# A change to a kernel

A Trainium2 kernel in Tile. Each change is traced through the code before it is run; then its result is given, and at the end why.

## The inputs

From the reference program:

~~~python
D_MODEL = 1024
BATCH = 1
SEQ = 1024
DEPTH = 1
DEC_BATCH = 8
DEC_SEQ = 1
PAST_LEN = 512
PAGE_SIZE = 128
D_MIX = D_MODEL
HEAD_DIM = 64
D_NSA = D_MIX // 2
N_HEADS = D_NSA // HEAD_DIM
N_KV = 2
GROUP = N_HEADS // N_KV
D_KV = 2 * N_KV * HEAD_DIM
CMP_BLOCK = 64
N_SELECT = 16
WINDOW = 512
Q_BLOCK = 64
D_POOL = D_MIX // 4
POOL_WINDOWS = (2, 4, 8, 16)
N_POOL_GROUPS = 4
POOL_GROUP_DIM = D_POOL // N_POOL_GROUPS
POOL_MAX = 16
D_GMLP = D_MIX - D_NSA - D_POOL
N_GMLP_GROUPS = 4
GMLP_GROUP_DIM = D_GMLP // N_GMLP_GROUPS
CHUNK = 128
D_IN = 2 * D_NSA + 3 * D_KV + 3 * N_HEADS + 2 * D_POOL + 3 * D_GMLP
EPS = 1e-6
NEG_INF = -1e30
SEL_FORCED = 1e4
SEL_INVALID = -1e4
kernel_name = 'hymba_nsa_pool_gmlp_step'
_first_inputs = setup_inputs
_narrow_inputs = setup_inputs
~~~

The reference program's inputs, by name, type and shape:

~~~text
x_prompt: float32 [1, 1024, 1024]
x_sample: float32 [8, 1, 1024]
cache_kv_cmp: float32 [1, 40, 128, 2, 2, 64]
cache_kv_sel: float32 [1, 40, 128, 2, 2, 64]
cache_kv_win: float32 [1, 8, 512, 2, 2, 64]
state_pool: float32 [1, 8, 15, 256]
page_table: int32 [8, 4]
norm_pre: float32 [1, 1024]
w_in: float32 [1, 1024, 3096]
cmp_pe: float32 [1, 2, 64, 64]
cmp_w1: float32 [1, 2, 64, 64]
cmp_w2: float32 [1, 2, 64, 64]
pool_w: float32 [1, 4, 64, 64]
pool_scale: float32 [1, 256]
gmlp_norm: float32 [1, 256]
gmlp_ws: float32 [1, 4, 128, 128]
gmlp_bs: float32 [1, 4, 128]
w_out: float32 [1, 1024, 1024]
norm_post: float32 [1, 1024]
~~~

## The kernel

This version passes the check below. Parts that the changes do not touch are left out, as marked.

~~~python
from contextlib import ExitStack
from inspect import isgeneratorfunction
import numpy as np
import concourse.bass as bass
import concourse.tile as tile
from concourse import mybir
from concourse._compat import with_exitstack
F32 = mybir.dt.float32
F16 = mybir.dt.float16
I32 = mybir.dt.int32
AF = mybir.ActivationFunctionType
ALU = mybir.AluOpType
AX = mybir.AxisListType
NT = 1032
CH = 344
NEG = -1e30
EPS = 1e-6
SLOTS = [(k, g) for g in range(4) for k in range(2)]
(G_KSK, G_KWK, G_KSV, G_KWV, G_Q, G_KCK, G_KCV, G_ZC0, G_U0, G_ZC1, G_U1,
 G_PIN0, G_ZB0, G_PIN1, G_ZB1, G_V0, G_ZA) = (0, 1, 2, 3, 4, 8, 9, 10, 11, 12, 13, 14, 15, 16, 17, 18, 19)
# ... lines 21 to 25 left out
    o = 0
    for name, n in items:
        table[name] = (o, n)
        o += n
    return o
NCT = _lay(CT, [("ts", 1024), ("tw", 640)])
NCP = _lay(CP, [("tc", 128), ("mc", 128), ("sl", 8), ("bm", 8),
                ("cnt", 32), ("qsc", 4)])
# ... lines 34 to 40 stand in the diff
    nc = tc.nc
    V, S, G, Y = nc.vector, nc.scalar, nc.gpsimd, nc.sync
    PS = bass.MemoryType.PSUM
    fp = ctx.enter_context(tc.tile_pool(name="fp", bufs=2, space=PS))
    sp = ctx.enter_context(tc.tile_pool(name="sp", bufs=2, space=PS))
    op = ctx.enter_context(tc.tile_pool(name="op", bufs=2, space=PS))
    C = tc.alloc_tile_pool(name="C", bufs=1, side="left")
    W = tc.alloc_tile_pool(name="W", bufs=1, side="left")
    X = tc.alloc_tile_pool(name="X", bufs=1, side="left")
    RW = tc.alloc_tile_pool(name="RW", bufs=1, side="right")
    D = tc.alloc_tile_pool(name="D", bufs=1, side="right")
    ctx.enter_context(tc.manual_schedule())
    def mm(out, l, r, st, en):
        nc.tensor.matmul(out, lhsT=l, rhs=r, start=st, stop=en)
    bg = []
    posts = []
    hold = {}
# ... lines 58 to 63 left out
    def run_post(p):
        r = p() if p is not None else None
        if r is not None:
            bg.append(r)
# ... lines 68 to 70 left out
                next(r)
            except StopIteration:
                bg.remove(r)
    def flush():
        while posts:
            run_post(posts.pop(0))
    def need(*keys):
        n = 0
# ... lines 79 to 84 stand in the diff
    now = [0.0]
    pool = [0.0]
    def later(us):
        pool[0] = max(pool[0], now[0]) + us
        return pool[0]
    def until(t):
        while now[0] < t:
            yield
    def busy(n=1):
        return "attn" in hold and live[0] + n > 5
    def grab(n=1):
        live[0] += n
    def wait(*keys):
        while any(k not in hold for k in keys):
            yield 0, None
    def settle():
        n = 0
        flush()
# ... lines 103 to 108 stand in the diff
        r = next(gen, None)
        if r is None:
            return None
        flush()
        if r[1] is not None:
            posts.append(r[1])
        now[0] += r[0]
        return r[0]
# ... lines 117 to 127 left out
    kl = [C.tile([128, NT], F16, name=f"kl{b}") for b in range(2)]
    vn = [C.tile([128, 18, 128], F16, name=f"vn{b}") for b in range(2)]
    mxg = C.tile([128, 2, 2, NT], F16, name="mxg")
# ... lines 131 to 142 left out
    vnd = C.tile([128, 2, 8], F32, name="vnd")
    wpl = C.tile([128, 2, 256], F16, name="wpl")
    one1 = C.tile([128, 128], F32, name="one1")
    oda = C.tile([128, 64], F32, name="oda")
    psc2 = C.tile([128, 2], F32, name="psc2")
    R = X.tile([128, NT], F32, name="R")
    xh = [X.tile([128, NT], F16, name=f"xh{k}") for k in range(8)]
    xl = [X.tile([128, NT], F16, name=f"xl{k}") for k in range(8)]
    cet = D.tile([128, NCE], F32, name="cet")
    ssq = D.tile([128, 8], F32, name="ssq")
    nhalf32 = D.tile([128, 32], F32, name="nhalf32")
# ... lines 154 to 165 left out
    def ccd(name):
        o, n = CD[name]
        return cdt[:, o:o + n]
    def cce(name):
        o, n = CE[name]
        return cet[:, o:o + n]
    def t32(name, shape=None, dt=F32):
        return W.tile(shape or [128, NT], dt, tag="t32", name=name, bufs=5)
    pet = pett.rearrange("p (r c) -> p r c", r=2)
    bst = bstt.rearrange("p (f i) -> p f i", f=2)
    w1b = [swl[:, :, 0:128], swl[:, :, 128:256]]
    w2k = swl[:, :, 256:512]
    w2v = swl[:, :, 512:576]
# ... lines 179 to 185 stand in the diff
        else:
            raw = RW.tile([128, 8, 128], F32, tag="raw", name=f"raw{gi}", bufs=1)
        if gi == "vg":
            Y.dma_start(raw, A["wvg"][:, :, 0:128])
            rg = D.tile([128, 8, 24], F32, name="rawg")
            Y.dma_start(rg, A["wvg"][:, :, 128:152])
# ... lines 192 to 198 stand in the diff
        raws[gi] = raw
    def split_w(gi):
        raw = raws.pop(gi)
        if gi == "vg":
            ws = D.tile([128, 2, 8, 152], F16, tag="vs", name="wsvg", bufs=1)
            parts = ((raw[0], 0, 128), (raw[1], 128, 152))
        else:
# ... lines 206 to 217 stand in the diff
            if "attn" in hold:
                later(3.8)
                G.tensor_scalar(r, r, 64.0, None, ALU.mult)
                G.tensor_tensor(ws[:, 1, :, a:b], r, ws[:, 0, :, a:b], ALU.subtract)
            else:
                V.scalar_tensor_tensor(ws[:, 1, :, a:b], r, 64.0, ws[:, 0, :, a:b], ALU.mult, ALU.subtract)
        wsp[gi] = ws
    def hilo(hi, lo, src):
        S.activation(hi, src, AF.Copy)
# ... lines 227 to 233 stand in the diff
        g = ccd("gpre")[:, k:k + 1]
        S.activation(xh[k], x, AF.Copy, scale=g)
# ... lines 236 to 249 stand in the diff
        if n not in pgv:
            pgv[n] = Y.value_load(ptt[0:1, n:n + 1], min_val=0, max_val=39)
        return bass.ds(pgv[n], 1)
    draw = {}
    def load_cmp(b):
        t = D.tile([128, 2, 512], F32, tag="draw", name=f"cr{b}", bufs=2)
        for j in range(4):
            Y.dma_start(t[:, :, j * 128:(j + 1) * 128],
                        A["ccmp"][page(b, j)].rearrange("o p (r c) -> (o p) r c", r=2))
        draw["c", b] = t
    def load_kv(kv, b):
        t = D.tile([128, 2, 512], F32, tag="draw", name=f"{kv}r{b}", bufs=2)
        for j in range(4):
            Y.dma_start(t[:, 0, j * 128:(j + 1) * 128],
                        A["csel" + kv][page(b, j)].rearrange("o p c -> (o p) c"))
        Y.dma_start(t[:, 1], A["cwin" + kv][b])
        draw[kv, b] = t
    dloads = [("c", b) for b in range(8)] + [("k", b) for b in range(8)] + [("v", b) for b in range(8)]
    def nxt_load():
        if dloads:
            kind, b = dloads.pop(0)
            if kind == "c":
                load_cmp(b)
            else:
                load_kv(kind, b)
    def dhl(name):
        return D.tile([128, 2, 1024], F16, tag="dhl", name=name, bufs=2)
    def small_w():
        for o, n, dst in ((0, 832, swl), (832, 256, wpl)):
            r = D.tile([128, n], F32, tag="draw", name=f"swr{o}", bufs=2)
            Y.dma_start(r, A["sw"][:, o:o + n])
            S.activation(dst[:, 0], r, AF.Copy, scale=64.0)
            V.scalar_tensor_tensor(dst[:, 1], r, 64.0, dst[:, 0], ALU.mult, ALU.subtract)
        r2 = D.tile([128, 4, 128], F32, tag="draw", name="swr2", bufs=2)
        Y.dma_start(r2, A["sw"][:, 1088:1600].rearrange("p (g i) -> p g i", g=4))
        V.tensor_tensor(r2, r2, cce("tril").unsqueeze(1).to_broadcast([128, 4, 128]), ALU.mult)
        r2f = r2.rearrange("p g i -> p (g i)")
# ... lines 287 to 295 stand in the diff
    V.memset(nhalf, -0.5)
    V.memset(nhalf32, -0.5)
    V.memset(one1, 1.0)
    split_w(G_KSK)
    pa = [sp.tile([128, 1024], F32, tag="s", name=f"pa{i}") for i in range(2)]
    pf = [fp.tile([128, 512], F32, tag="f", name=f"pf{i}") for i in range(2)]
    def t_mms(ps, ws, c, k, st, en):
        c0 = c * CH
        mm(ps, ws[:, 0, k], xh[k][:, c0:c0 + CH], st, False)
        mm(ps, ws[:, 0, k], xl[k][:, c0:c0 + CH], False, False)
        mm(ps, ws[:, 1, k], xh[k][:, c0:c0 + CH], False, en)
# ... lines 307 to 365 stand in the diff
    Y.dma_start(bstt, A["cx"][:, 384:640])
    V.tensor_scalar(rsn, rst, -1.0 / 64, None, ALU.mult)
    V.tensor_scalar(rsh, rst, 1.0 / 128, None, ALU.mult)
    V.tensor_scalar(rsc, rst, 2.0 ** -17, None, ALU.mult)
    V.tensor_scalar(psc2, ccd("psc"), 1.0 / 128, None, ALU.mult)
    def evac(t, ps, c, scale):
        c0 = c * CH
        V.scalar_tensor_tensor(t[:, c0:c0 + CH], ps, scale, R[:, c0:c0 + CH], ALU.mult, ALU.mult)
    def post_k(b, t):
        G.dma_start(A[("o_ks", "o_kw")[b]][0], t)
        kh = t32(f"kh{b}", [128, NT], F16)
        S.activation(kh, t, AF.Copy)
        V.tensor_tensor(kl[b], t, kh, ALU.subtract)
# ... lines 379 to 381 left out
        V.tensor_copy(knw[b][:, 0], kh[:, 1024:NT])
        V.tensor_copy(knw[b][:, 1], kl[b][:, 1024:NT])
    def post_v(b, t):
        G.dma_start(A[("o_ks", "o_kw")[b]][1], t)
        vh = D.tile([128, 2, 1152], F16, tag="vs", name=f"vh{b}", bufs=1)
        G.memset(vh[:, :, NT:1152], 0.0)
        hilo(vh[:, 0, :NT], vh[:, 1, :NT], t)
        Y.dma_start_transpose(out=vn[b], in_=vh.rearrange("p a c -> p (a c)"))
    def post_q(g, t):
        tv = t[:, 0:1024].rearrange("p (i c) -> p i c", c=128)
        for k in range(2):
            a = k * 64
            S.activation(qa[a:a + 64, :, 2 * g + k], tv[a:a + 64], AF.Copy)
        V.tensor_copy(qd32[:, g], t[:, 1024:NT])
        for k in range(2):
            a, b = k * 64, 64 - k * 64
            V.tensor_tensor(qa[b:b + 64, :, 2 * g + k], tv[a:a + 64], qa[a:a + 64, :, 2 * g + k], ALU.subtract)
    for gg, b in ((g0, 0), (g1, 1)):
        t = t32(f"tk{b}")
# ... lines 401 to 409 stand in the diff
        if gi in nxt:
            split_w(nxt[gi])
        if gi in nx2:
            load_w(nx2[gi])
    def tgroup(gi, scale, post, pre=None):
        while busy(2):
            yield 0, None
        grab()
        prefetch(gi)
        ws = wsp[gi]
        t = t32(f"t{gi}")
        for c in range(3):
            if c == 0 and pre is not None:
                evac(t, pre, c, scale)
                continue
            ps = fp.tile([128, 512], F32, tag="f", name=f"ps{gi}_{c}")[:, :CH]
            for k in range(8):
                t_mms(ps, ws, c, k, k == 0, k == 7)
            def done(c=c, ps=ps):
                evac(t, ps, c, scale)
                if c == 2:
                    return post(t)
            yield 3.5, done
    def compress(jobs, nm, fin):
        ps = sp.tile([128, 1024], F32, tag="s", name=f"cps{nm}")
# ... lines 435 to 439 left out
        def done():
            th = D.tile([128, 1024], F32, tag="th", name=f"th{nm}", bufs=1)
            S.activation(th, ps, AF.Tanh, scale=1.0 / 128)
            V.scalar_tensor_tensor(th, th, 1.0, ps, ALU.add, ALU.mult)
            for q, (r, hl, c0, dst) in enumerate(jobs):
                V.tensor_reduce(dst, th[:, q * 512:q * 512 + 512].rearrange("p (n c) -> p n c", c=64), AX.X, ALU.add)
# ... lines 446 to 448 left out
    def add_pe(b):
        x = draw["c", b]
# ... lines 451 to 453 left out
    def prep(kind, b):
        x = draw.pop((kind, b))
        hl = dhl(f"{kind}h{b}")
        xf = x.rearrange("p r c -> p (r c)")
        S.activation(hl[:, 0], xf, AF.Copy)
        (G if kind in PARAM["gp"] else V).tensor_tensor(hl[:, 1], xf, hl[:, 0], ALU.subtract)
        chl[kind, b] = hl
        nxt_load()
    def dec_cmp():
        add_pe(0)
        add_pe(1)
        prep("c", 0)
        yield 0, None
        for b in range(8):
            if b < 6:
                add_pe(b + 2)
            if b < 7:
                prep("c", b + 1)
            hl = chl.pop(("c", b))
            yield compress([(r, hl, r * 512, ms[:, r, b * 8:b * 8 + 8]) for r in range(2)], f"d{b}", f"cd{b}")
    kchl = {}
    def post_kc(r, t):
        G.dma_start(A["o_kc"][r], t)
        x = t32(f"xk{r}", [128, 1024])
        V.tensor_tensor(x.rearrange("p (n c) -> p n c", c=64), t[:, 0:1024].rearrange("p (n c) -> p n c", c=64),
                        pet[:, r].unsqueeze(1).to_broadcast([128, 16, 64]), ALU.add)
        hl = t32(f"kch{r}", [128, 2, 1024], F16)
        hilo(hl[:, 0], hl[:, 1], x)
        kchl[r] = hl
    def prompt_cmp():
# ... lines 484 to 487 left out
        for r in range(2):
            S.activation(mph[:, r, 0], mp[:, r], AF.Copy, scale=2.0 ** -7)
            V.scalar_tensor_tensor(mph[:, r, 1], mp[:, r], 2.0 ** -7, mph[:, r, 0], ALU.mult, ALU.subtract)
# ... lines 491 to 497 left out
        ps = op.tile([128, 512], F32, tag="o", name="kcps")
# ... lines 499 to 509 left out
        def done():
            kf = kca.rearrange("p h k n -> p h (k n)")
            S.activation(kf[:, 0], ps[:, 0:32], AF.Copy, scale=2.0 ** -12)
            V.memset(kf[:, 1], 0.0)
            for k in range(2):
                r, c = slice(k * 64, k * 64 + 64), slice(k * 16, k * 16 + 16)
                V.scalar_tensor_tensor(kf[r, 1, c], ps[r, c], 2.0 ** -12, kf[r, 0, c], ALU.mult, ALU.subtract)
            vc = D.tile([128, 64], F32, name="vc")
            S.activation(vc, o2, AF.Copy, scale=2.0 ** -12)
            vb = t32("vb", [128, 8, 64])
# ... lines 520 to 524 left out
    def cmp_attn(bt):
# ... lines 526 to 529 left out
        ps = fp.tile([128, 512], F32, tag="f", name=f"sc{bt}")
        for t4 in range(4):
            i = bt * 4 + t4
            for s in range(8):
                o = ps[:, t4 * 128 + s * 16:t4 * 128 + s * 16 + 16]
                mm(o, qa[:, i, s], kca[:, 0, s % 2], True, False)
                mm(o, qa[:, i, s], kca[:, 1, s % 2], False, True)
        def done():
            B4 = [128, 4, 8, 16]
            t = t32(f"ct{bt}", B4)
# ... lines 540 to 542 left out
            m = W.tile([128, 32], F32, tag="cm", name=f"cm{bt}", bufs=1)
# ... lines 544 to 549 left out
            V.tensor_tensor(tf, tf, mb, ALU.subtract)
# ... lines 551 to 560 left out
            hl = t32(f"chl{bt}", [128, 2, 512], F16)
            tt = t.rearrange("p i s n -> p (i s n)")
            S.activation(hl[:, 0], tt, AF.Copy)
            yield
            V.tensor_tensor(hl[:, 1], tt, hl[:, 0], ALU.subtract)
            Y.dma_start_transpose(out=pct[:, bt * 8:bt * 8 + 8], in_=hl.rearrange("p h c -> p (h c)"))
            hold[f"pct{bt}"] = 1
            grab(-2)
        yield 1.7, done
    def dec_q():
        V.memset(qd, 0.0)
        for k in range(2):
            a = k * 64
            src = qd32[a:a + 64].rearrange("p g b -> p b g")
            V.tensor_copy(qd[a:a + 64, 0, :, k * 4:k * 4 + 4], src)
            V.tensor_tensor(qd[a:a + 64, 1, :, k * 4:k * 4 + 4], src, qd[a:a + 64, 0, :, k * 4:k * 4 + 4],
# ... lines 577 to 583 stand in the diff
                              xx[k][:, 1024:NT].unsqueeze(2).to_broadcast([128, 8, 8]))
        yield 0, None
        yield 0, None
        ws = wsp["vg"]
        ps = op.tile([128, 512], F32, tag="o", name="gps")
        for k in range(8):
            mm(ps[0:64, 0:24], xdr[:, 0, k], ws[:, 0, k, 128:152], k == 0, False)
            mm(ps[0:64, 0:24], xdr[:, 1, k], ws[:, 0, k, 128:152], False, False)
            mm(ps[0:64, 0:24], xdr[:, 0, k], ws[:, 1, k, 128:152], False, k == 7)
        def done():
            gt = D.tile([64, 8, 3], F32, name="gt")
            gs = D.tile([64, 3], F32, name="gs")
            rr = D.tile([64, 8], F32, name="rr")
            rc = D.tile([64, 1], F32, name="rc")
            V.tensor_tensor(rr, R[0:64, 1024:NT], cce("oneh")[0:64], ALU.mult)
            V.tensor_reduce(rc, rr, AX.X, ALU.add)
            V.tensor_scalar(rc, rc, -1.0 / 64, None, ALU.mult)
            V.tensor_tensor(gt, ps[0:64, 0:24].rearrange("p (s j) -> p s j", j=3),
                            cce("gsel")[0:64].rearrange("p (s j) -> p s j", j=3), ALU.mult)
            V.tensor_reduce(gs, gt.rearrange("p s j -> p j s"), AX.X, ALU.add)
            S.activation(gs, gs, AF.Exp, scale=rc)
            yield
            V.tensor_scalar(igd[0:64, 0:1], gs[:, 1:2], 1.0, 2.0 ** -10, ALU.add, ALU.mult)
            V.tensor_scalar(igd[64:128, 0:1], gs[:, 2:3], 1.0, 2.0 ** -10, ALU.add, ALU.mult)
            V.tensor_scalar(igd[0:64, 1:2], gs[:, 0:1], 1.0, 2.0 ** -10, ALU.add, ALU.mult)
            hold["igd"] = 1
        yield 0.65, done
    def dec_k():
        st = sp.tile([128, 2, 8, 4, 16], F32, tag="s", name="st")
        for b in range(8):
            if b == 0:
                prep("k", 0)
            if b < 7:
                prep("k", b + 1)
            hl = chl.pop(("k", b))
            for br in range(2):
                for j in range(4):
                    c0 = br * 512 + j * 128
                    mm(st[:, br, b, j], hl[:, 0, c0:c0 + 128], qd[:, :, b], True, False)
                    mm(st[:, br, b, j, 0:8], hl[:, 1, c0:c0 + 128], qd[:, 0, b], False, True)
            def done(b=b):
                both = D.tile([128, 2, 4, 16, 8], F32, tag="th", name="stl", bufs=1)
                lo, sts = both[:, 0], both[:, 1]
                for br in range(2):
                    lb = lo[:, :, br * 8:br * 8 + 8].rearrange("p j b h -> p b j h")
                    S.activation(lb, st[:, br, :, :, 8:16], AF.Copy)
                    V.tensor_tensor(sts[:, :, br * 8:br * 8 + 8].rearrange("p j b h -> p b j h"),
                                    st[:, br, :, :, 0:8], lb, ALU.add)
                hold["sts"] = sts
            yield 0.45, (done if b == 7 else None)
    def dec_soft():
        prep("v", 0)
        mdh = D.tile([128, 2, 2, 64], F16, name="mdh")
        for r in range(2):
            S.activation(mdh[:, r, 0], ms[:, r], AF.Copy, scale=2.0 ** -7)
            V.scalar_tensor_tensor(mdh[:, r, 1], ms[:, r], 2.0 ** -7, mdh[:, r, 0], ALU.mult, ALU.subtract)
# ... lines 640 to 647 left out
        ps = op.tile([128, 512], F32, tag="o", name="kcdp")
# ... lines 649 to 655 left out
        def done_a():
            S.activation(kcd[:, 0], ps[:, 0:64], AF.Copy, scale=2.0 ** -12)
            V.scalar_tensor_tensor(kcd[:, 1], ps[:, 0:64], 2.0 ** -12, kcd[:, 0], ALU.mult, ALU.subtract)
            S.activation(vcd[:, 0], ps[:, 64:192], AF.Copy, scale=2.0 ** -12)
            V.scalar_tensor_tensor(vcd[:, 1], ps[:, 64:192], 2.0 ** -12, vcd[:, 0], ALU.mult, ALU.subtract)
# ... lines 661 to 664 left out
        s2 = sp.tile([128, 1024], F32, tag="s", name="s2")
# ... lines 666 to 672 left out
        def done_b():
            pd = D.tile([128, 640], F32, tag="th", name="pd", bufs=1)
            V.tensor_tensor_reduce(pd[:, 0:520], s2[:, 0:520], cce("td"), cce("nsl"), 3e38, ALU.add, ALU.min,
                                   sm[:, 0:1])
            S.activation(pd[:, 0:520], pd[:, 0:520], AF.Exp, bias=sm[:, 0:1], scale=-1.0, accum_out=sm[:, 1:2])
# ... lines 678 to 682 left out
            S.activation(ph[:, 0, 0:520], pd[:, 0:520], AF.Copy, scale=sm[:, 1:2])
            yield
            V.scalar_tensor_tensor(ph[:, 1, 0:520], pd[:, 0:520], sm[:, 1:2], ph[:, 0, 0:520],
                                   ALU.mult, ALU.subtract)
            ptd = D.tile([128, 10, 128], F16, name="ptd")
            Y.dma_start_transpose(out=ptd, in_=ph.rearrange("p h c -> p (h c)"))
# ... lines 689 to 695 left out
        def done_c():
            pc = D.tile([64, 64], F32, name="pc")
            V.tensor_tensor_reduce(pc, ps3[0:64, 0:64], cce("tcd")[0:64], cce("nsl")[0:64], 3e38, ALU.add, ALU.min,
                                   sm[0:64, 2:3])
            S.activation(pc, pc, AF.Exp, bias=sm[0:64, 2:3], scale=-1.0, accum_out=sm[0:64, 3:4])
# ... lines 701 to 704 left out
            S.activation(pch[:, 0], pc, AF.Copy, scale=sm[0:64, 3:4])
            V.scalar_tensor_tensor(pch[:, 1], pc, sm[0:64, 3:4], pch[:, 0], ALU.mult, ALU.subtract)
            pcd = D.tile([128, 1, 64], F16, name="pcd")
            Y.dma_start_transpose(out=pcd, in_=pch.rearrange("p h c -> p (h c)"))
            hold["pcd"] = pcd
        yield 0.15, done_c
    def dec_v():
# ... lines 712 to 714 left out
        for b in range(8):
# ... lines 716 to 718 left out
            if b == 0:
# ... lines 720 to 723 left out
                p2 = pcd[:, 0]
                mm(od[:, 0], vcd[:, 0], p2, False, False)
                mm(od[:, 0], vcd[0:64, 1], p2[0:64], False, False)
# ... lines 727 to 733 left out
            def done():
                t = D.tile([128, 64], F32, name="odt")
                S.activation(t, od[:, 1], AF.Copy)
                V.tensor_tensor(oda, od[:, 0], t, ALU.add)
            yield 0.45, (done if b == 7 else None)
    def n_mms(ps, ws, i, c0, n):
        for k in range(8):
            a, l = xh[k][:, i * 128:i * 128 + 128], xl[k][:, i * 128:i * 128 + 128]
            mm(ps, a, ws[:, 0, k, c0:c0 + n], k == 0, False)
            mm(ps, l, ws[:, 0, k, c0:c0 + n], False, False)
            mm(ps, a, ws[:, 1, k, c0:c0 + n], False, k == 7)
    def d_mms(ps, ws, c0):
        for k in range(8):
            w0, w1 = ws[:, 0, k, c0:c0 + 128], ws[:, 1, k, c0:c0 + 128]
            mm(ps, w0, xh[k][:, 1024:NT], k == 0, False)
            mm(ps, w0, xl[k][:, 1024:NT], False, False)
            mm(ps, w1, xh[k][:, 1024:NT], False, k == 7)
    yza_t = {}
    def vgroup():
        big = C.tile([128, 2, 8, 256], F32, tag="yza", name="vbig")
        yza_t["v"] = big
        v32 = big[:, 0]
        ws = wsp[G_V0]
        for h in range(2):
# ... lines 758 to 766 stand in the diff
        d_mms(ps[:, 0:8], ws, 0)
        d_mms(ps[:, 8:16], wg, 0)
        def done_d(ps=ps):
            V.scalar_tensor_tensor(vnd, ps[:, 0:16].rearrange("p (f b) -> p f b", f=2), 1.0 / 64,
                                   R[:, 1024:NT].unsqueeze(1).to_broadcast([128, 2, 8]), ALU.mult, ALU.mult)
            sqd = D.tile([128, 16], F32, name="sqd")
            vf = vnd.rearrange("p f b -> p (f b)")
# ... lines 774 to 795 stand in the diff
                n_mms(pv[:, t], wg, i0 + t, 0, 152)
            def done_1(i0=i0, n=n, pv=pv):
                S.activation(v32[:, i0:i0 + n, 128:256], pv[:, :, 0:128], AF.Copy, scale=1.0 / 64)
                for t in range(n):
                    S.activation(invg[:, i0 + t].rearrange("p s j -> p (s j)"), pv[:, t, 128:152], AF.Exp,
                                 scale=rsn[:, i0 + t:i0 + t + 1])
                if i0 == 6:
                    V.tensor_scalar(invg, invg, 1.0, 2.0 ** -10, ALU.add, ALU.mult)
# ... lines 804 to 806 left out
    def vnorm():
        big = yza_t.pop("v")
        v32, sq = big[:, 0], big[:, 1]
        S.activation(sq, v32, AF.Square)
# ... lines 811 to 816 left out
        V.tensor_scalar(ss, ss, 1.0 / 64, EPS, ALU.mult, ALU.add)
        ssf = ss.rearrange("p t g -> p (t g)")
        G.tensor_tensor(ssf, ssf, nhalf32, ALU.pow)
# ... lines 820 to 825 left out
        S.activation(vnh[:, 0], v32, AF.Copy)
        G.tensor_tensor(vnh[:, 1], v32, vnh[:, 0], ALU.subtract)
        G.dma_start(A["o_gv"], v32[:, 7])
        yield from until(later(6.0))
        hold["vn"] = 1
    def zagroup(c):
        prefetch(G_ZA + c)
# ... lines 833 to 836 left out
        ws = wsp[G_ZA + c]
        def half(h):
            ps = fp.tile([128, 4, 128], F32, tag="f", name=f"zps{c}{h}")
            for t4 in range(4):
                n_mms(ps[:, t4], ws, h * 4 + t4, 0, 128)
                if t4 == 1:
                    yield 2.7, None
            def done():
                for t4 in range(4):
                    i = h * 4 + t4
                    S.activation(yza[:, i, c * 128:c * 128 + 128], ps[:, t4], AF.Tanh, scale=rsh[:, i:i + 1])
# ... lines 848 to 851 left out
        ps = fp.tile([128, 512], F32, tag="f", name=f"zdps{c}")
        d_mms(ps[:, 0:8], ws, 0)
        def done_d():
            zt = C.tile([128, 2, 8], F32, tag="zt", name=f"zt{c}", bufs=2)
            V.scalar_tensor_tensor(zt[:, 0], ps[:, 0:8], 1.0 / 64, R[:, 1024:NT], ALU.mult, ALU.mult)
            S.activation(zt[:, 1], zt[:, 0], AF.Tanh, scale=0.5)
# ... lines 858 to 872 left out
    def post_silu(nm):
        def f(t):
            while busy():
                yield
            grab()
            y = t32(f"y{nm}")
            S.activation(y, t, AF.Tanh, scale=0.5)
            yield
            if nm[1] == "b":
                V.scalar_tensor_tensor(y, y, 1.0, t, ALU.add, ALU.mult)
            else:
                G.tensor_scalar(y, y, 1.0, None, ALU.add)
                G.tensor_tensor(y, y, t, ALU.mult)
                yield from until(later(4.0))
            grab(-1)
            yield
            hold[nm] = y
        return f
    def post_u(f2):
        def f(t):
            while f"zc{f2}" not in hold:
                yield
            G.tensor_tensor(t, t, hold.pop(f"zc{f2}"), ALU.mult)
            grab(-1)
            yield from until(later(2.3))
            hold[f"w{f2}"] = t
        return f
# ... lines 900 to 906 left out
            V.tensor_scalar(yc[:, 1024:NT], vnd[:, f2], ccd("ws0")[:, f2:f2 + 1], ccd("bs0")[:, f2:f2 + 1],
                            ALU.mult, ALU.add)
# ... lines 909 to 936 left out
    def post_pin(f2):
        def f(t):
# ... lines 939 to 947 left out
            for h in range(2):
# ... lines 949 to 969 left out
                for k in range(2):
# ... lines 971 to 974 left out
                    if h == 0:
                        n0 = 16
                        V.tensor_tensor(df[r, 0:16], src[r, 16:32], ccp("cnt")[r, f2 * 16:f2 * 16 + 16], ALU.mult)
                        V.tensor_tensor(df[r, 0:16], df[r, 0:16], t[r, 0:16], ALU.subtract)
                    V.scalar_tensor_tensor(df[r, n0:], src[r, 16 + n0:528], 1.0 / w, t[r, h * 512 + n0:h * 512 + 512],
                                           ALU.mult, ALU.subtract)
                S.activation(hl[:, 0, c], df, AF.Copy)
                if h == 1:
                    dd = W.tile([128, 2, 8], F32, tag="sd", name=f"sd{f2}", bufs=1)
                    V.tensor_copy(dsh[:, :, 15], t[:, 1024:NT])
                    G.dma_start(A["o_ps"][f2], dsh[:, :, 1:16])
                    for k in range(2):
# ... lines 987 to 989 left out
                        V.scalar_tensor_tensor(dd[r, 1], dd[r, 0], 1.0 / w, t[r, 1024:NT], ALU.mult, ALU.subtract)
                    S.activation(hl[:, 0, 1024:NT], dd[:, 1], AF.Copy)
                yield
                G.tensor_tensor(hl[:, 1, c], df, hl[:, 0, c], ALU.subtract)
                tend = later(1.2)
                grab(-1)
            V.tensor_tensor(hl[:, 1, 1024:NT], dd[:, 1], hl[:, 0, 1024:NT], ALU.subtract)
# ... lines 997 to 1001 left out
    def poolmm(f2):
# ... lines 1003 to 1007 left out
        def fin():
            S.activation(mxp[:, f2, 0], y, AF.Copy)
            G.tensor_tensor(mxp[:, f2, 1], y, mxp[:, f2, 0], ALU.subtract)
# ... lines 1011 to 1013 left out
        for c in range(3):
            ps = fp.tile([128, 512], F32, tag="f", name=f"pp{f2}{c}")[:, :CH]
            c0 = c * CH
            mm(ps, w[:, 0], hl[:, 0, c0:c0 + CH], True, False)
            mm(ps, w[:, 0], hl[:, 1, c0:c0 + CH], False, False)
            mm(ps, w[:, 1], hl[:, 0, c0:c0 + CH], False, True)
            def done(c=c, c0=c0, ps=ps):
                V.scalar_tensor_tensor(y[:, c0:c0 + CH], ps, psc2[:, f2:f2 + 1], y[:, c0:c0 + CH],
# ... lines 1022 to 1026 left out
    def weave(main, side, per):
        owed = 0.0
        while True:
            c = chunk(main)
            if c is None:
                return
            bg_step()
            owed += c
            while side and owed >= per:
                owed -= per
                if chunk(side[0]) is None:
                    side.pop(0)
                    continue
# ... lines 1040 to 1061 stand in the diff
    while side:
        drain(side.pop(0))
    settle()
# ... lines 1065 to 1071 stand in the diff
        return (0, i + 1, 0), (1, n, i + 1)
    def qk(u):
        i, s0, nh = u
        nt = i + 1 + min(i + 1, 5)
        P = AT.tile([128, nh, nt * 128], F32, tag="P", name=f"P{i}_{s0}", bufs=2)
        sm = AT.tile([128, nh, 4], F32, tag="sm", name=f"sm{i}_{s0}", bufs=4)
        for h in range(nh):
            s = s0 + h
# ... lines 1080 to 1083 left out
            banks = []
            for br, n, o in spans(i):
                T = n * 128
# ... lines 1087 to 1096 left out
                banks.append((ps, z))
            for (br, n, o), (ps, z) in zip(spans(i), banks):
                T = n * 128
# ... lines 1100 to 1103 left out
                S.activation(p, p, AF.Exp, bias=sm[:, h, br:br + 1], scale=-1.0, accum_out=sm[:, h, 2 + br:3 + br])
        return P, sm
    def norm_a(u, P, sm):
# ... lines 1107 to 1110 left out
        H = AT.tile([128, 2, nh, nt * 128], F16, tag="H", name=f"H{i}_{s0}", bufs=2)
        for h in range(nh):
            for br, n, o in spans(i):
                c = slice(o * 128, (o + n) * 128)
                S.activation(H[:, 0, h, c], P[:, h, c], AF.Copy, scale=sm[:, h, 2 + br:3 + br])
        return H
    def norm_b(u, P, sm, H):
        i, s0, nh = u
        nt = i + 1 + min(i + 1, 5)
        for h in range(nh):
            for br, n, o in spans(i):
                c = slice(o * 128, (o + n) * 128)
                V.scalar_tensor_tensor(H[:, 1, h, c], P[:, h, c], sm[:, h, 2 + br:3 + br], H[:, 0, h, c],
                                       ALU.mult, ALU.subtract)
        pt = AT.tile([128, 2 * nh * nt, 128], F16, tag="T", name=f"T{i}_{s0}", bufs=3)
        Y.dma_start_transpose(out=pt, in_=H.rearrange("p a h c -> p (a h c)"))
# ... lines 1127 to 1173 left out
    def open_out():
        X.release()
        outp["O"] = tc.alloc_tile_pool(name="O", bufs=1, side="left", reuse_waits="tile")
# ... lines 1177 to 1236 left out
    def outproj(i):
        O = outp["O"]
        xr = O.tile([128, 1024], F32, tag="xr", name=f"xr{i}", bufs=1)
# ... lines 1240 to 1254 left out
        for n in range(2):
# ... lines 1256 to 1266 left out
            def done(n=n, c=c, ps=ps):
                if n == 0:
                    rows[0] = t32(f"o32{i}", [128, 1024])
                o32 = rows[0]
                S.activation(o32[:, c], ps, AF.Square, accum_out=sq[:, n:n + 1])
# ... lines 1272 to 1275 left out
    def dec_out():
        yield from wait("mxp0", "mxp1", "mxg0", "mxg1")
        O = outp["O"]
        while len(wo) < 8:
            yield 0, None
        ps = fp.tile([128, 512], F32, tag="f", name="dops")
        for dt in range(8):
            o = ps[:, dt * 8:dt * 8 + 8]
            for f in range(8):
                if f < 4:
                    r = md[:, 0, f], md[:, 1, f]
                else:
                    t = hold["mx"] if f < 6 else mxg
                    r = t[:, (f - 4) % 2, 0, 1024:NT], t[:, (f - 4) % 2, 1, 1024:NT]
# ... lines 1290 to 1296 left out
        both = W.tile([128, 2, 64], F32, tag="dsh", name="dsq", bufs=1)
        sq = both[:, 0]
        xsd = both[:, 1].rearrange("p (a b) -> p a b", a=8)
        Y.dma_start(xsd, A["xTs"])
        def done():
            S.activation(sq, ps[:, 0:64], AF.Square)
# ... lines 1303 to 1307 left out
        mm(ps2[:, 0:64], one1, sq, True, True)
        def fin():
            r = O.tile([128, 8], F32, name="dor")
            V.tensor_reduce(r, ps2[:, 0:64].rearrange("p (d b) -> p b d", b=8), AX.X, ALU.add)
            V.tensor_scalar(r, r, 1.0 / 1024, 4096 * EPS, ALU.mult, ALU.add)
            G.tensor_tensor(r, r, nhalf[:, 0:8], ALU.pow)
            yield
            V.tensor_tensor(o32, o32, r.unsqueeze(1).to_broadcast([128, 8, 8]), ALU.mult)
            V.tensor_tensor(o32, o32, ccd("gpost").unsqueeze(2).to_broadcast([128, 8, 8]), ALU.mult)
            V.tensor_tensor(o32, o32, xsd, ALU.add)
            Y.dma_start(A["o_yd"], o32)
# ... lines 1319 to 1323 left out
    fill = []
    side = []
    def take(budget):
        banks = 0
        c = 0
        while side and c == 0:
            c = chunk(side[0])
            if c is None:
                side.pop(0)
# ... lines 1333 to 1335 left out
        if c:
            budget -= c
            banks = 1
        while budget > 0 and fill and banks < PARAM["banks"]:
            c = chunk(fill[0])
            if c is None:
                fill.pop(0)
                continue
            if c == 0:
                break
# ... lines 1346 to 1352 stand in the diff
             open_out()]
    side += [cmp_attn(1), dec_mix(), cmp_attn(0), gmlp(0), gmlp(1), poolmm(1), poolmm(0), dec_out()]
    pend = {}
    n = len(units)
    owed = 0.0
    G.dma_start(A["o_kww"], A["cwin"])
    for st in range(n + 3):
        t0 = now[0]
# ... lines 1361 to 1370 left out
        if st >= n:
            bg_step()
            take(PARAM["s2" if "O" in outp else "s1"])
        else:
            i, s0, nh = units[st]
            size = nh * (i + 1 + min(i + 1, 5))
            now[0] += 0.19 * size
            owed = take(owed + PARAM["s2" if "O" in outp else "s1"] - 0.19 * size)
            now[0] = max(now[0], t0 + 0.33 * size + 0.8)
        if st >= 3:
# ... lines 1381 to 1385 left out
            if e == 8:
                fill.append(outproj(v[0]))
    while fill or side:
# ... lines 1389 to 1392 left out
        now[0] += 1.0
# ... lines 1394 to 1396 left out
def _consts():
# ... lines 1398 to 1429 left out
    put(ce, CE, "bones", (p // 64) == (np.arange(128)[None] // 64))
# ... lines 1431 to 1453 left out
def _layout(inp):
# ... lines 1455 to 1459 left out
    xT = np.concatenate([x.T, xs.T], axis=1)
# ... lines 1461 to 1482 left out
    ws = a["gmlp_ws"][0]
    bs = a["gmlp_bs"][0]
    gn = a["gmlp_norm"][0]
# ... lines 1486 to 1518 left out
def kernel(**inputs):
# ... lines 1520 to 1523 left out
    A = {}
    for k, v in arrays.items():
        A[k[3:-5]] = nc.dram_tensor(k, v.shape, mybir.dt.from_np(v.dtype), kind="ExternalInput").ap()
    for k, shape in _SPEC.items():
        A[k] = nc.dram_tensor(f"{k}_dram", shape, F32, kind="ExternalOutput").ap()
# ... lines 1529 to 1535 left out
    pr = lambda n: kv[n][:1024][None, None]
# ... lines 1537 to 1539 left out
    ps = o["o_ps"].transpose(2, 3, 0, 1).reshape(1, 8, 15, 256)
# ... lines 1541 to 1544 left out
~~~

## The check

Each version is built for the chip and then run in the instruction-level simulator with its race detector on. The run must end, and the outputs must be finite and agree with the reference within bounds. A version can fail by a data race, a semaphore race, a deadlock, NaN or inf, wrong values, a read of memory that it has not written, or a refusal by the build. The simulator fills memory that was never written with NaN and refuses most reads of bytes that still belong to an earlier tile. Tile gives a tile its slot at its first write; tiles of one tag take their slots in the order in which the code first writes them, while other ready work may be reordered; a deadlock over slots is found when the kernel is built.

## Change 1, to the kernel above

~~~diff
--- before.py
+++ after.py
@@ -34,7 +34,7 @@
 NCE = _lay(CE, [("ident", 128), ("bones", 128), ("tril", 128), ("oneh", 8), ("td", 520), ("tcd", 64),
                 ("gsel", 24), ("nsl", 1)])
 NCD = _lay(CD, [("gpre", 8), ("gpost", 8), ("psc", 2), ("gn", 2), ("ws0", 2), ("bs0", 2)])
-PARAM = {"s1": 5.2, "s2": 5.4, "banks": 2, "gp": "v", "p0": 4.0, "p1": 4.0, "p2": 1.8, "p3": 2.5}
+PARAM = {"s1": 5.2, "s2": 5.4, "banks": 2, "gp": "v", "p0": 4.0, "p1": 4.0, "p2": 3.0, "p3": 2.5}
 NCX = 128 + 256 + 256
 @with_exitstack
 def tile_hymba(ctx: ExitStack, tc: tile.TileContext, A: dict):
@@ -79,6 +79,7 @@
         while any(k not in hold for k in keys):
             flush()
             bg_step()
+            now[0] += 1.0
             n += 1
             assert n < 60, keys
     live = [0]
@@ -103,6 +104,7 @@
         while bg:
             bg_step()
             flush()
+            now[0] += 1.0
             n += 1
             assert n < 60
     def chunk(gen):
@@ -179,7 +181,7 @@
     w2b = [swl[:, :, 576:704], swl[:, :, 704:832]]
     raws = {}
     wsp = {}
-    early = (G_KWK, G_KWV, "vg", G_Q + 1, G_Q + 3, G_KCV, G_ZA + 1, G_ZA + 3)
+    early = (G_KWK, G_KWV, "vg", G_Q + 1, G_Q + 3, G_KCV, G_ZA, G_ZA + 2)
     def load_w(gi):
         if gi in early:
             raw = D.tile([128, 8, 128], F32, tag="rawd", name=f"raw{gi}", bufs=1)
@@ -192,7 +194,9 @@
             raw = (raw, rg)
         elif gi == G_KSK:
             Y.dma_start(raw[:, 0:2], A["wt"][gi][:, 0:2])
-            load_x(0)
+            xraw[0] = t32("xr0")
+            for a, b in ((0, CH), (CH, NT)):
+                Y.dma_start(xraw[0][:, a:b], A["xT"][0][:, a:b])
             Y.dma_start(raw[:, 2:8], A["wt"][gi][:, 2:8])
         else:
             Y.dma_start(raw, A["wt"][gi])
@@ -206,12 +210,15 @@
             ws = X.tile([128, 2, 8, 128], F16, tag="ws", name=f"ws{gi}", bufs=2)
             parts = ((raw, 0, 128),)
             if gi == G_KSK:
-                for k0, k1 in ((0, 2), (2, 8)):
+                g = ccd("gpre")[:, 0:1]
+                for q in range(2):
+                    k0, k1 = ((0, 2), (2, 8))[q]
+                    a, b = ((0, CH), (CH, NT))[q]
                     S.activation(ws[:, 0, k0:k1], raw[:, k0:k1], AF.Copy, scale=64.0)
+                    S.activation(xh[0][:, a:b], xraw[0][:, a:b], AF.Copy, scale=g)
                     V.scalar_tensor_tensor(ws[:, 1, k0:k1], raw[:, k0:k1], 64.0, ws[:, 0, k0:k1],
                                            ALU.mult, ALU.subtract)
-                    if k0 == 0:
-                        split_x(0)
+                    V.scalar_tensor_tensor(xl[0][:, a:b], xraw[0][:, a:b], g, xh[0][:, a:b], ALU.mult, ALU.subtract)
                 parts = ()
         for r, a, b in parts:
             S.activation(ws[:, 0, :, a:b], r, AF.Copy, scale=64.0)
@@ -227,7 +234,10 @@
         V.tensor_tensor(lo, src, hi, ALU.subtract)
     xraw = {}
     def load_x(k):
-        xraw[k] = t32(f"xr{k}")
+        if k in (2, 3, 6, 7):
+            xraw[k] = D.tile([128, NT], F32, tag="draw", name=f"xr{k}", bufs=2)
+        else:
+            xraw[k] = t32(f"xr{k}")
         Y.dma_start(xraw[k], A["xT"][k])
     def split_x(k):
         x = xraw[k]
@@ -236,14 +246,12 @@
         V.scalar_tensor_tensor(xl[k], x, g, xh[k], ALU.mult, ALU.subtract)
     def sq_x(k):
         x = xraw.pop(k)
-        if k == 0:
-            S.activation(acc, x, AF.Square)
-            return
-        if k in (2, 5):
-            G.tensor_tensor(x, x, x, ALU.mult)
+        e, a = (G, acc[1]) if k % 2 else (V, acc[0])
+        if k < 2:
+            S.activation(a, x, AF.Square)
         else:
             S.activation(x, x, AF.Square)
-        (G if k in (1, 3, 4) else V).tensor_tensor(acc, acc, x, ALU.add)
+            e.tensor_tensor(a, a, x, ALU.add)
     pgv = {}
     def page(b, j):
         n = b * 4 + j
@@ -287,9 +295,10 @@
         S.activation(wst[:, 0], r2f, AF.Copy, scale=64.0)
         V.scalar_tensor_tensor(wst[:, 1], r2f, 64.0, wst[:, 0], ALU.mult, ALU.subtract)
     S.dma_start(cdt, A["cd"])
-    acc = t32("acc")
+    acc = [t32("acc0"), t32("acc1")]
     load_w(G_KSK)
     load_x(1)
+    load_w(G_KWK)
     load_x(2)
     load_x(3)
     Y.dma_start(ptt, A["pt"])
@@ -307,59 +316,60 @@
     g0 = [pa[0][:, 0:CH], pa[0][:, 512:512 + CH], pf[0][:, :CH]]
     g1 = [pa[1][:, 0:CH], pa[1][:, 512:512 + CH], pf[1][:, :CH]]
     ws0 = wsp[G_KSK]
+    def k_mms(g, ws, k):
+        for c in range(3):
+            t_mms(g[c], ws, c, k, k == 0, k == 7)
+    pq = pf[0][:, 352:361]
+    pr2 = pf[0][:, 368:376]
     for k in range(8):
         if k < 7:
             split_x(k + 1)
         sq_x(k)
-        if k + 4 < 8:
+        if k == 0:
+            split_w(G_KWK)
+        if 4 <= k + 4 < 8:
             load_x(k + 4)
         if k == 2:
-            load_w(G_KWK)
-        if k == 4:
             load_w(G_KSV)
             Y.dma_start(cet, A["ce"])
-        if k == 5:
-            split_w(G_KWK)
-        if k == 7:
+        if k == 6:
+            split_w(G_KSV)
+        if k == 3:
             load_w(G_KWV)
-        for c in range(3):
-            t_mms(g0[c], ws0, c, k, k == 0, k == 7)
+        k_mms(g0, ws0, k)
+        if k > 1:
+            k_mms(g1, wsp[G_KWK], k - 2)
         for b in range(k * 4, k * 4 + 4):
             page(b // 4, b % 4)
-    ws1 = wsp[G_KWK]
-    for k in range(8):
-        t_mms(g1[0], ws1, 0, k, k == 0, k == 7)
-    pq = pf[0][:, 352:361]
-    pr2 = pf[0][:, 368:376]
-    for i in range(8):
-        mm(pq[:, i:i + 1], acc[:, i * 128:i * 128 + 128], one1[:, 0:1], True, True)
-    mm(pq[0:8, 8:9], acc[:, 1024:NT], one1[:, 0:1], True, True)
+    k_mms(g1, wsp[G_KWK], 6)
+    for i in range(9):
+        for q in range(2):
+            if i < 8:
+                mm(pq[:, i:i + 1], acc[q][:, i * 128:i * 128 + 128], one1[:, 0:1], q == 0, q == 1)
+            else:
+                mm(pq[0:8, 8:9], acc[q][:, 1024:NT], one1[:, 0:1], q == 0, q == 1)
+    k_mms(g1, wsp[G_KWK], 7)
     ssd = D.tile([8, 1], F32, name="ssd")
     rsd = D.tile([8, 1], F32, name="rsd")
     V.tensor_scalar(ssq, pq[:, 0:8], 1.0 / 1024, EPS, ALU.mult, ALU.add)
     G.tensor_tensor(rst, ssq, nhalf[:, 0:8], ALU.pow)
     V.tensor_scalar(ssd, pq[0:8, 8:9], 1.0 / 1024, EPS, ALU.mult, ALU.add)
     G.tensor_tensor(rsd, ssd, nhalf[0:8, 0:1], ALU.pow)
-    split_w(G_KSV)
     dg = t32("dg", [128, 8, 128])
     V.tensor_tensor(dg, cce("ident").unsqueeze(1).to_broadcast([128, 8, 128]),
                     rst.unsqueeze(2).to_broadcast([128, 8, 128]), ALU.mult)
     dgd = D.tile([8, 8], F32, name="dgd")
     V.tensor_scalar(dgd, cce("ident")[0:8, 0:8], rsd, None, ALU.mult)
-    for c in (1, 2):
-        for k in range(8):
-            t_mms(g1[c], ws1, c, k, k == 0, k == 7)
-    prs = [op.tile([128, 512], F32, tag="o", name=f"pr{q}") for q in range(2)]
-    mm(prs[0], one1, dg[:, 0:4].rearrange("p a b -> p (a b)"), True, True)
-    mm(prs[1], one1, dg[:, 4:8].rearrange("p a b -> p (a b)"), True, True)
-    mm(pr2, one1[0:8], dgd, True, True)
-    S.activation(R[:, 0:512], prs[0], AF.Copy)
-    S.activation(R[:, 512:1024], prs[1], AF.Copy)
-    V.tensor_copy(R[:, 1024:NT], pr2)
     ws2 = wsp[G_KSV]
     p2 = op.tile([128, 512], F32, tag="o", name="p2")
     for k in range(8):
         t_mms(p2[:, :CH], ws2, 0, k, k == 0, k == 7)
+    for q in range(2):
+        pr = op.tile([128, 512], F32, tag="o", name=f"pr{q}")
+        mm(pr, one1, dg[:, q * 4:q * 4 + 4].rearrange("p a b -> p (a b)"), True, True)
+        S.activation(R[:, q * 512:q * 512 + 512], pr, AF.Copy)
+    mm(pr2, one1[0:8], dgd, True, True)
+    V.tensor_copy(R[:, 1024:NT], pr2)
     Y.dma_start(cpt, A["cp"])
     Y.dma_start(pett, A["cx"][:, 0:128])
     Y.dma_start(gnb, A["cx"][:, 128:384])
@@ -401,9 +411,8 @@
         for c in (2, 0, 1):
             evac(t, gg[c], c, 1.0 / 64)
         post_k(b, t)
-    order = [G_KSV, G_KWV, G_V0, "vg", G_Q, G_Q + 1, G_Q + 2, G_Q + 3, G_KCK, G_KCV,
-             G_ZA, G_ZA + 1, G_ZA + 2, G_ZA + 3,
-             G_ZC0, G_U0, G_ZC1, G_U1, G_PIN1, G_ZB1, G_PIN0, G_ZB0]
+    order = [G_KSV, G_KWV, G_Q, G_Q + 1, G_Q + 2, G_Q + 3, G_V0, "vg", G_KCK, G_KCV,
+             G_ZC0, G_ZA, G_ZA + 1, G_ZA + 2, G_ZA + 3, G_U0, G_ZC1, G_U1, G_PIN1, G_ZB1, G_PIN0, G_ZB0]
     nxt = {a: b for a, b in zip(order, order[1:])}
     nx2 = {a: b for a, b in zip(order, order[2:])}
     def prefetch(gi):
@@ -577,7 +586,7 @@
                             ALU.subtract)
     qdf = [qd[:, h].rearrange("p b h -> p (b h)") for h in range(2)]
     def dec_gates():
-        xdr = D.tile([128, 2, 8, 64], F16, tag="th", name="xdr", bufs=1)
+        xdr = D.tile([128, 2, 8, 64], F16, tag="dhl", name="xdr", bufs=2)
         for h, xx in ((0, xh), (1, xl)):
             for k in range(8):
                 G.tensor_copy(xdr[:, h, k].rearrange("p (b h) -> p b h", h=8),
@@ -758,9 +767,11 @@
             ps = fp.tile([128, 4, 128], F32, tag="f", name=f"v0ps{h}")
             for t4 in range(4):
                 n_mms(ps[:, t4], ws, h * 4 + t4, 0, 128)
+                if t4 == 1:
+                    yield 2.7, None
             def done_0(h=h, ps=ps):
                 S.activation(v32[:, h * 4:h * 4 + 4, 0:128], ps, AF.Copy, scale=1.0 / 64)
-            yield 5.4, done_0
+            yield 2.7, done_0
             prefetch((G_V0, "vg")[h])
         wg = wsp["vg"]
         ps = fp.tile([128, 512], F32, tag="f", name="vdps")
@@ -774,22 +785,22 @@
             V.tensor_tensor(sqd, vf, vf, ALU.mult)
             hold["sqd"] = sqd
         yield 1.3, done_d
-        yield 0, None
-        ps = op.tile([128, 512], F32, tag="o", name="vsps")
-        sqd = hold["sqd"]
-        mm(ps[:, 0:16], cce("bones"), sqd, True, True)
-        def done_s(ps=ps):
-            vf = vnd.rearrange("p f b -> p (f b)")
-            V.tensor_scalar(sqd, ps[:, 0:16], 1.0 / 64, EPS, ALU.mult, ALU.add)
-            G.tensor_tensor(sqd, sqd, nhalf32[:, 0:16], ALU.pow)
-            yield
-            yield
-            V.tensor_tensor(vf, vf, sqd, ALU.mult)
-            for f in range(2):
-                V.tensor_scalar(vnd[:, f], vnd[:, f], ccd("gn")[:, f:f + 1], None, ALU.mult)
-            G.dma_start(A["o_gvs"], vnd)
-        yield 0.1, done_s
         for i0, n in ((0, 3), (3, 3), (6, 2)):
+            if i0 == 3:
+                ps = op.tile([128, 512], F32, tag="o", name="vsps")
+                sqd = hold["sqd"]
+                mm(ps[:, 0:16], cce("bones"), sqd, True, True)
+                def done_s(ps=ps):
+                    vf = vnd.rearrange("p f b -> p (f b)")
+                    V.tensor_scalar(sqd, ps[:, 0:16], 1.0 / 64, EPS, ALU.mult, ALU.add)
+                    G.tensor_tensor(sqd, sqd, nhalf32[:, 0:16], ALU.pow)
+                    yield
+                    yield
+                    V.tensor_tensor(vf, vf, sqd, ALU.mult)
+                    for f in range(2):
+                        V.tensor_scalar(vnd[:, f], vnd[:, f], ccd("gn")[:, f:f + 1], None, ALU.mult)
+                    G.dma_start(A["o_gvs"], vnd)
+                yield 0.1, done_s
             ps = fp.tile([128, 512], F32, tag="f", name=f"v1ps{i0}")
             pv = ps[:, 0:n * 152].rearrange("p (t c) -> p t c", c=152)
             for t in range(n):
@@ -1040,22 +1051,25 @@
                 bg_step()
     def group_q(g):
         return tgroup(G_Q + g, qs[:, g:g + 1], lambda t: post_q(g, t))
-    small_w()
-    nxt_load()
-    nxt_load()
-    side = [dec_cmp()]
+    def small():
+        small_w()
+        nxt_load()
+        nxt_load()
+        yield 0, None
+    side = [small(), dec_cmp()]
     weave(tgroup(G_KSV, 1.0 / 64, lambda t: post_v(0, t), pre=p2[:, :CH]), side, PARAM["p0"])
     weave(tgroup(G_KWV, 1.0 / 64, lambda t: post_v(1, t)), side, PARAM["p0"])
-    weave(vgroup(), side, PARAM["p0"])
-    side.append(dec_gates())
     for g in range(4):
         weave(group_q(g), side, PARAM["p1"])
     flush()
     dec_q()
-    side += [dec_k(), dec_soft()]
+    side += [dec_k()]
+    weave(vgroup(), side, PARAM["p2"])
+    side += [dec_gates(), dec_soft()]
     weave(tgroup(G_KCK, 1.0 / 64, lambda t: post_kc(0, t)), side, PARAM["p2"])
     weave(tgroup(G_KCV, 1.0 / 64, lambda t: post_kc(1, t)), side, PARAM["p2"])
     side += [prompt_cmp(), dec_v()]
+    weave(tgroup(G_ZC0, 1.0 / 64, post_silu("zc0")), side, PARAM["p2"])
     Y.dma_start(ctt, A["ct"])
     for c in range(4):
         weave(zagroup(c), side, PARAM["p3"])
@@ -1065,7 +1079,7 @@
     D.release()
     AT = tc.alloc_tile_pool(name="AT", bufs=1, side="right", reuse_waits="tile")
     outp = {}
-    live[0] = 0
+    live[0] = 1
     hold["attn"] = 1
     def spans(i):
         n = min(i + 1, 5)
@@ -1346,7 +1360,7 @@
             banks += len(posts) > 0
             budget -= c
         return min(budget, 0.0)
-    fill += [tgroup(G_ZC0, 1.0 / 64, post_silu("zc0")), tgroup(G_U0, 1.0 / 128, post_u(0)),
+    fill += [tgroup(G_U0, 1.0 / 128, post_u(0)),
              tgroup(G_ZC1, 1.0 / 64, post_silu("zc1")), tgroup(G_U1, 1.0 / 128, post_u(1)),
              tgroup(G_PIN1, 1.0 / 64, post_pin(1)), tgroup(G_ZB1, 1.0 / 64, post_silu("zb1")),
              tgroup(G_PIN0, 1.0 / 64, post_pin(0)), early_wo(), tgroup(G_ZB0, 1.0 / 64, post_silu("zb0")),
~~~

### Trace

1. Hunks in order.
 - `PARAM["p2"]` 1.8→3.0, and `now[0] += 1.0` in `need` and `settle`.
 - `early` becomes ZA, ZA+2 (tag "rawd"). `xr0` loads in two column pieces, and x0 is split inside `split_w(G_KSK)`.
 - xr2, 3, 6, 7 move to D tag "draw". `acc` becomes two t32 tiles.
 - The first matmul loop interleaves g0 and g1 and splits KSV at k == 6. Each `pq` column is accumulated from two matmuls.
 - p2 now comes before pr0 and pr1 in tag "o" (2 slots).
 - `order` changes, `xdr` goes to "dhl", and vgroup is re-cut.
 - small, dec_k, vgroup, dec_gates and ZC0 are rescheduled, and `live[0] = 1`.

2. x0. `load_w(G_KSK)` sets `xraw[0]` and loads columns 0:344 and 344:1032. `split_w(G_KSK)` for q=0,1 writes `xh[0][:, a:b]`, then `xl[0][:, a:b]`, covering all 1032 columns. ws covers k 0:2 and 2:8. `xraw = {}` is executed before either call. `cdt` is loaded by `S.dma_start(cdt...)` first. Nothing is left unwritten.

3. t32 slots (5). xr0, xr1 are loaded. k=0: acc0 is first written by `S.activation(a, x, AF.Square)`, then xr4. k=1: acc1 is written, then xr5. The live set at xr5 is xr1 (already last read), acc0, acc1, xr4, xr5, with xr0 free after sq_x(0). It fits. Middle trip k=4: e=V, `x` is squared on S and added to acc0. Last, k=7: G adds to acc1. The first touches at k=0 and k=1 write rather than add, so no unwritten accumulator is read. The GpSimd operands are SBUF fp32, legal.

4. draw slots (2): xr2, xr3; xr6 is loaded at k=2 after sq_x(2), xr7 at k=3 after sq_x(3). `split_x(k+1)` needs xr4 at k=3 and xr7 at k=6: both are requested earlier. Slot size goes from 4096 to 4128 bytes, 64 bytes over two slots; the D total cannot be formed. small_w takes the tag later.

5. Raw tiles. KWK sits in "rawd", is split at k=0, and KWV reuses it at k=3. KSV sits in RW "raw" at k=2, after KSK's split. Each has its last reader traced first.

6. ws slots (2). KSK and KWK fill them; KSV is first written at k=6 while ws0 is still needed at k=7. Can this cycle? S holds at KSV's Copy until ws0 is free. g0 at k=7 needs xh[7], xl[7]; `split_x(k + 1)` at k=6 stands before `split_w(G_KSV)` on both S and V. The V add of sq_x(6) needs only S's square, also earlier. PE before g0 k=7 runs g0 k=6 and g1 k=4, with weights split at k=0. At k=7 g0's calls precede g1's. The xr7 DMA is already queued on Y at k=3. So PE reaches its last ws0 read without anything behind the held Copy, and no cycle forms. The remaining question is whether the scheduler accepts a slot request traced before the release; a first write that waits while other ready work goes on covers it.

7. g1. Trips k=2..7 give index 0..5, then 6, then 7, so start is at 0 and stop at 7. Banks: pa[0] two, pa[1] two, pf[0], pf[1]. Open groups share no bank. pq and pr2 live in pf[0], whose g0[2] group stopped at k=7. The Trainium skill's PSUM page says a first matmul clears bits over its whole bank but keeps data, so g0[2]'s sums survive. Each pq column does q=0 start, q=1 add, consecutively, before the next column's clear. The intervening `k_mms(g1, ..., 7)` is in other banks.

8. p2 is held until `evac(t, pre, c, scale)`, which stands on V behind the `tk0` and `tk1` evacs; those read columns of R copied from pr1, the third tile. Would pr1 demand p2's slot? pr0 is released after its copy into R, and slots come from a free pool, so pr1 takes pr0's slot. A strict rotation would deadlock, but it is not what Tile is described as doing. PE order p2, pr0, pr1 is consistent.

9. `order`. Each `prefetch` splits next, then loads next-next. prefetch(KWV): split Q, load Q+1. prefetch(Q+3): split V0, load vg. In vgroup h=0: split vg, load KCK; h=1: split KCK into Q+3's slot, load KCV. V0's ws is still used by `d_mms(ps[:, 0:8], ws, 0)` and is safe until prefetch(KCK), after those matmuls. ZA and ZA+2 load before `D.release()`. Adjacent RW raws ZA+3, U0, ZC1 each follow a split. At prefetch(U0), ZC1 is already loaded.

10. done_d is posted at its yield, and `chunk` runs posts after the next `next(gen)`, main or side, thus before the i0=3 matmul is built. At i0=3, `hold["sqd"]` exists. The rows for i0 = 0, 3, 6 still all run.

11. dec_q runs after `flush()`, so post_q(3) has filled qd32 and qa. dec_k follows with qd ready. `stl` occupies "th" until dec_soft reads it; xdr in "th" would have blocked there, but it moved to "dhl", 2048 bytes in a 4096-byte slot. At xdr, only k7's hl precedes it and its matmuls are traced; prep("v", 0) comes after the gate matmuls. `wsp["vg"]` exists because dec_gates is appended after vgroup. "vs" then holds wsvg with vh0, vh1 behind it.

12. small() heads the side list, so swl precedes dec_cmp. `cet` was loaded at k=2, before "tril" is read.

13. ZC0 before attention. t takes one count, post_silu adds one and drops one, so y remains: `live[0] = 1` matches, and post_u(0) drops one. In t32 kch0, kch1, t, y leave a fifth slot for vb; other users of those lines are left out. `until` in `settle` now advances, so later(4.0) and later(6.0) finish within 60 trips.

14. Weighing: no certain fault is found. The riskiest access is KSV's ws write at k=6, closed by `split_x(k + 1)` standing ahead of it; second is pr1's slot, closed by pr0's copy into R. The residual danger is a slot deadlock, or a space total in D that cannot be formed. The forecast is a pass.

Verdict before the run: it passes the check (chance of passing: 75 in 100).

### Result

The version passed the check.

## Why change 1 passed

A near version deadlocked:

~~~text
DeadlockException: Deadlock detected!
Tile xdr_2244 (needed by I-2245, InstTensorCopy from kernel.py::592) is waiting for a slot of tag 'th' of pool 'D' (bufs=1); all of that tag's slots are held by stl_2213.
Tile vr2_2436 (needed by I-2437, InstDMACopy from kernel.py::271) is waiting for a slot of tag 'draw' of pool 'D' (bufs=2); all of that tag's slots are held by vr0_2032, vr1_2106.
If the tiles on a line above must be live at the same time, raise bufs= for their tag or give some of them another tag.
  line 1543, in kernel: with tile.TileContext(nc) as tc:
~~~

From that version to this one:

~~~diff
--- before.py
+++ after.py
@@ -587,5 +587,5 @@
     qdf = [qd[:, h].rearrange("p b h -> p (b h)") for h in range(2)]
     def dec_gates():
-        xdr = D.tile([128, 2, 8, 64], F16, tag="th", name="xdr", bufs=1)
+        xdr = D.tile([128, 2, 8, 64], F16, tag="dhl", name="xdr", bufs=2)
         for h, xx in ((0, xh), (1, xl)):
             for k in range(8):
~~~

The easiest place to break was `xdr` in `dec_gates`. The change now queues `dec_k` first and appends `[dec_gates(), dec_soft()]` after `vgroup`. So `stl`, D tag "th" with `bufs=1`, is first written before `xdr` and kept through `hold["sts"] = sts` for the decode softmax.

With `xdr` also in "th", `xdr` needs that one slot. The gate matmuls read `xdr` and are traced ahead of `dec_soft`'s work. The likely cycle is that the consumer of `sts` stands behind those matmuls, but its lines are left out. The message names the first half directly: `xdr_2244` waits while `stl_2213` holds the slot. Its second line, `vr2_2436` behind `vr0_2032` and `vr1_2106`, is likely a consequence.

The only differing line puts `xdr` in "dhl" with `bufs=2`. There the latest tiles are the `dec_k` splits of b = 6 and 7, whose matmuls are all traced before `dec_gates` runs. A slot therefore frees without anything that depends on `xdr`. `xdr` takes 2048 bytes per partition in a 4096-byte slot. In the earlier kernel `dec_gates` was queued before `dec_k`, so "th" was safe there.

The deciding rules are slot at first write and tag tiles in code order, which come from the stated check, together with the written order that `tc.manual_schedule()` keeps on each engine in this kernel; the message confirms the holder.

On a chip. No chip run of this version is shown, and a pass in the simulator leaves that open.

The trace in hindsight. The forecast was right. Step 11 decided it: it named `stl` in "th" and the move of `xdr` to "dhl". Two statements there are false. "only k7's hl precedes it": all eight `dec_k` tiles precede `xdr`, and those of b = 6 and 7 are the last two in the slots. "'vs' then holds wsvg with vh0, vh1 behind it": both `post_v` groups run before `vgroup`, so `vh0` and `vh1` come first and `wsvg` follows. The pass settles, for this build, the open doubts of steps 4, 6 and 8: the D space, the early KSV `ws` request, and `pr1` taking a slot while `p2` is held. Step 13 leaned on left-out lines for t32.

To carry over. When generators that share a `bufs=1` tag are reordered, check whether the tile written first is held for a reader queued behind work that needs the second tile; if so, raise `bufs` for that tag or give the second tile another tag whose holders are released by work already traced.
